# Gated delta and linear attention layer with routed mixture-of-experts feed-forward

A Trainium2 kernel in raw Bass, and a series of changes to it. Each change is traced through the code, then its result is given.

After the attention part, the kernel routes 288 tokens to 4 of 32 experts and works through the experts in 16 pairs per round, with 64 slots per expert and one to five rounds. In each loop iteration the tensor engine gathers tokens into `bank[3]` and `bank[4]`, runs the up and down projections in `bank[0]` to `bank[2]`, and scatters the previous pair's output through `bank[7]` and `bank[3]`. The vector engine builds the one-hot matrix `G` and its gate-weighted copy `GG`, computes the gated activation, fills `yT` and adds the scattered rows into `hT`. The scalar engine copies PSUM into `xeT`, `yr` and `S` and evaluates the sigmoid. The engines run separate streams ordered by counting semaphores, whose awaited values grow with the loop index.

## The inputs

The reference program's inputs, by name, type and shape:

~~~text
x_prompt: float32 [1, 256, 1024]
x_sample: float32 [8, 4, 1024]
state_gdn_conv: float32 [1, 8, 3, 1536]
state_gdn: float32 [1, 8, 4, 128, 128]
state_gla: float32 [1, 8, 4, 64, 128]
rms_mix_w: float32 [1, 1024]
w_in: float32 [1, 1024, 3608]
conv_w: float32 [1, 4, 1536]
gdn_a_log: float32 [1, 4]
gdn_dt_bias: float32 [1, 4]
gdn_norm_w: float32 [1, 128]
gla_gk_w: float32 [1, 16, 256]
gla_gk_b: float32 [1, 256]
gla_norm_w: float32 [1, 128]
w_out: float32 [1, 1024, 1024]
rms_ffn_w: float32 [1, 1024]
w_router: float32 [1, 1024, 32]
b_router: float32 [1, 32]
w_up: float32 [1, 32, 1024, 2048]
b_up: float32 [1, 32, 2048]
w_down: float32 [1, 32, 1024, 1024]
b_down: float32 [1, 32, 1024]
rms_final_w: float32 [1024]
~~~

## The kernel

This version passes the check below. Parts that the changes do not touch are left out, as marked.

~~~python
from contextlib import ExitStack
import concourse.bass as bass
from concourse import mybir
P = 128
F32 = mybir.dt.float32
I32 = mybir.dt.int32
ALU = mybir.AluOpType
ACT = mybir.ActivationFunctionType
AX_X = mybir.AxisListType.X
D = 1024
KT = D // P
SEQ, NB, NS = 256, 8, 4
SMP = NB * NS
T = SEQ + SMP
NTT = 3
TN = [P, P, SMP]
TO = [0, P, 2 * P]
H = 4
QK = 512
CH = 3 * QK
HEAD = 3
RAW = HEAD + SEQ + NB * (HEAD + NS)
CW = RAW - HEAD
LEVELS = 7
E_N, TOPK, FF = 32, 4, 1024
CAP = 64
PAIRS = E_N // 2
EPS = 1e-6
NEG = -3.0e38
C_Z, C_A, C_B = 1536, 2048, 2052
C_GQ, C_GV, C_GG, C_LR = 2056, 2568, 3080, 3592
def program(nc, a, o):
    ctx = ExitStack()
    with ctx:
        def sb(name, shape, dt=F32):
            return ctx.enter_context(nc.sbuf_tensor(name, shape, dt))
        def sem(name):
            return ctx.enter_context(nc.semaphore(name))
        bank = [ctx.enter_context(nc.psum_tensor(f"bank{i}", [P, 512], F32)) for i in range(8)]
        def cut(base, at, *shape):
            n = 1
            for s in shape:
                n *= s
            v = base[:, at:at + n]
            if len(shape) == 2:
                v = v.rearrange("p (a b) -> p a b", a=shape[0])
            if len(shape) == 3:
                v = v.rearrange("p (a b c) -> p a b c", a=shape[0], b=shape[1])
            return v
        UNIT = 4096
# ... lines 51 to 54 left out
        KQ = cut(ring, S3, 2, H, T)
# ... lines 56 to 58 left out
        AT = cut(ring, S3 + 4608, 2 * H, P)
        ATs = cut(ring, S3 + 5632, H, SMP)
        U = cut(ring, S3 + 5760, 2 * H, P)
# ... lines 62 to 64 left out
        Y = cut(ring, S3 + 8064, 2 * H, P)
# ... lines 66 to 74 left out
        AG = cut(ring, S3 + 8064, 2 * H, P)
# ... lines 76 to 89 left out
        xeT = cut(xb, 0, KT, P)
        yr = xb[:, D:2 * D]
        yT = cut(xb, 2 * D, KT, P)
        hT = sb("hT", [P, KT, T])
        zg = sb("zg", [P, KT, T])
        zf = zg[:].rearrange("p a b -> p (a b)")
        gu = cut(zf, 0, 2, 4, CAP)
        aT = cut(zf, 512, 8, CAP)
        sg = cut(zf, 1024, 4, CAP)
        G = cut(zf, 1280, 3, P)
        GG = cut(zf, 1664, 3, P)
# ... lines 101 to 122 left out
        S = bTf[:, 0:T]
# ... lines 124 to 170 left out
        names = """ld_x ld_vec ld_gate ld_cst ld_sm ld_bias ld_st ld_router w_in1 w_in2
# ... lines 172 to 180 left out
            st_ok p_csr csr_ok out_done ld_ffn ld_fin lg_ok tri_ok rnd_ok G_ok
            p_gat p_up p_yd p_ty p_sc p_S w_used gu_rd gu_ok act_ok
            yb_ok sc_ok xe_ok yr_ok S_ok sig_ok ld_w0 ld_w1 ld_w2 ld_w3
            ld_w4 ld_w5 st_out st_out2 pp_ok pos_next acc_ok gexp_ok gu_cl ta_ok
            bp_ok ss3_ok rs3_in rs3_ok p_fin fin_x y_fin""".split()
        WSLOT = [3, 4, 2, 1, 5, 0]
        INV = [(l, t) for l in range(1, LEVELS) for t in ((0, 1, 2) if l == 1 else (0, 1))]
# ... lines 188 to 198 left out
            def __init__(self, eng):
                self.eng, self.n = eng, {}
            def tick(self, ins, name):
                ins.then_inc(sems[name], 1)
                self.n[name] = self.n.get(name, 0) + 1
            def done(self, ins, name):
                self.tick(ins, name)
                self.eng.wait_ge(sems[name], self.n[name])
        def wait(eng, name, value):
            if value > 0:
                eng.wait_ge(sems[name], value)
        def bc(ap, *shape):
            return ap.broadcast_to(list(shape))
        def samples(ap):
            return ap.rearrange("p (b j) -> p b j", b=NB)
        def hx(ap):
            return ap.unsqueeze(2)
# ... lines 216 to 263 left out
            def load_unit(e, u):
                if u < 4:
                    src = up[e, :, 4 * (u % 2):4 * (u % 2) + 4, :, u // 2, :]
                    for kk in range(4):
                        dst = slot[WSLOT[u]][:, 1024 * kk:1024 * (kk + 1)].rearrange("p (g c) -> p g c", g=2)
                        i = sp.dma_start(dst, src[:, kk])
                        i.then_inc(sems[f"ld_w{u}"], 16)
                else:
                    src = dn[e, :, 4 * (u - 4):4 * (u - 4) + 4, :]
                    dst = slot[WSLOT[u]].rearrange("p (k n) -> p k n", k=4)
                    sp.dma_start(dst, src).then_inc(sems[f"ld_w{u}"], 16)
# ... lines 275 to 383 left out
        def _(pe):
            c = Count(pe)
            def turn(out, src, n):
                return pe.transpose(out, src, ident[0:n, 0:n])
# ... lines 388 to 404 left out
            def project(u):
                wait(pe, f"w_in{1 + u % 2}", 16 * (u // 2 + 1))
                w = slot[1 + u % 2].rearrange("p (k n) -> p k n", k=KT)
                for n in range(4):
                    at = 1 + 4 * u + n
                    wait(pe, "proj_ok", at - 3)
                    for k in range(KT):
                        i = pe.matmul(bank[at % 4][:, 0:T], w[:, k, n * P:(n + 1) * P], hT[:, k, :],
                                      start=k == 0, stop=k == KT - 1)
                    c.tick(i, "p_proj")
            def conv_rows(u):
                if u < 3:
                    wait(pe, "conv_ok", u + 1)
                else:
                    wait(pe, "proj_ok", 21)
                for t in range(NTT):
                    at = 3 * u + t
                    wait(pe, "convt_ok", at - 2)
                    for n in range(4):
                        i = turn(bank[4 + at % 3][0:TN[t], n * P:(n + 1) * P],
                                 convT[:, n, TO[t]:TO[t] + TN[t]], P)
                    c.tick(i, "p_convt")
# ... lines 427 to 429 left out
            for k in range(KT):
                i = pe.matmul(bank[0][0:80, 0:T], wsm[:, k, :], hT[:, k, :], start=k == 0, stop=k == KT - 1)
            c.tick(i, "p_proj")
            project(0)
# ... lines 434 to 512 left out
            def heads(b, lhs, rhs, name, n=P):
                for h in range(H):
                    i = pe.matmul(b[0:n, h * P:(h + 1) * P], lhs(h), rhs(h), start=True, stop=True)
                if name:
                    c.tick(i, name)
# ... lines 518 to 575 left out
            def gla_state(t):
                for h in range(H):
                    r = 64 * (h % 2)
                    i = pe.matmul(bank[4][r:r + 64, (h // 2) * P:(h // 2) * P + P], kdg[:, t, 64 * h:64 * h + 64],
                                  vgr(t, h), start=True, stop=True)
                c.tick(i, "p_gch")
# ... lines 582 to 614 left out
            for u in range(2):
                wait(pe, "w_out", 16 * (u + 1)) if u == 0 else wait(pe, "w_out2", 16)
                w = slot[2 - u].rearrange("p (k n) -> p k n", k=KT)
                for n in range(4):
                    at = 29 + 4 * u + n
                    wait(pe, "proj_ok", at - 3)
                    for k in range(KT):
                        i = pe.matmul(bank[at % 4][:, 0:T], w[:, k, n * P:(n + 1) * P], zg[:, k, :],
                                      start=k == 0, stop=k == KT - 1)
                    c.tick(i, "p_proj")
            for h in range(6):
                wait(pe, "kdm_ok", h + 1)
                b0 = (4, 6)[h % 2]
                wait(pe, "st_ok", h - 1)
                for b in range(NB):
                    ob_ = bank[b0 + b // 4]
                    cols = slice((b % 4) * P, (b % 4) * P + P)
                    if h < 4:
                        i = pe.matmul(ob_[:, cols], kdm[0:SMP, b, :], vn[0:SMP, 2, h * P:(h + 1) * P], start=True, stop=True)
                    else:
                        for r in range(2):
                            hh = 2 * (h - 4) + r
                            i = pe.matmul(ob_[64 * r:64 * r + 64, cols], kdm[0:SMP, b, 64 * r:64 * r + 64],
                                          vg[0:SMP, 2, hh * P:(hh + 1) * P], start=True, stop=True)
                c.tick(i, "p_up_s")
            wait(pe, "proj_ok", 37)
            wait(pe, "st_ok", 6)
            for t in range(NTT):
                for j in range(2):
                    at = 2 * t + j
                    wait(pe, "x2_ok", at - 3)
                    for n in range(4):
                        i = turn(bank[4 + at % 4][0:TN[t], n * P:(n + 1) * P], hT[:, 4 * j + n, TO[t]:TO[t] + TN[t]], P)
                    c.tick(i, "p_x2")
            wait(pe, "xn_ok", 3)
            for k in range(KT):
                wait(pe, "xnT_ok", k - 3)
                for t in range(NTT):
                    i = turn(bank[k % 4][:, TO[t]:TO[t] + TN[t]], ot[0:TN[t], t, k * P:(k + 1) * P], TN[t])
                c.tick(i, "p_xnT")
            wait(pe, "xnT_ok", 8)
            wait(pe, "ld_router", 32)
            for t in range(NTT):
                for k in range(KT):
                    i = pe.matmul(bank[4][0:TN[t], E_N * t:E_N * (t + 1)], hT[:, k, TO[t]:TO[t] + TN[t]], wr[:, k, :],
                                  start=k == 0, stop=k == KT - 1)
            c.tick(i, "p_lg")
            wait(pe, "route_ok", 1)
            wait(pe, "tri_ok", 2)
            sel = lambda t: selm[0:TN[t], E_N * t:E_N * (t + 1)]
            for t in range(NTT):
                for t2 in range(t + 1):
                    lhs = ones[0:TN[t2], 0:TN[t]] if t2 < t else tri[0:TN[t], 0:TN[t]]
                    pe.matmul(bank[5][0:TN[t], E_N * t:E_N * (t + 1)], lhs, sel(t2), start=t2 == 0, stop=t2 == t)
            for t in range(NTT):
                i = pe.matmul(bank[6][0:32, 0:E_N], ones[0:TN[t], 0:32], sel(t), start=t == 0, stop=t == NTT - 1)
            c.tick(i, "p_pos")
            def rows_of_y(w):
                pe.wait_ge(sems["yb_ok"], w * 2)
                pe.wait_ge(sems["yr_ok"], w * 2)
                for j in range(2):
                    for n in range(4):
                        i = turn(bank[5 + j][:, n * P:(n + 1) * P], yT[:, 4 * j + n, :], P)
                    i.then_inc(sems["p_ty"], 1)
            def scatter(w):
                pe.wait_ge(sems["yr_ok"], w * 2 + 2)
                for d in range(KT):
                    if d >= 2:
                        pe.wait_ge(sems["sc_ok"], w * 8 + (d - 1))
                    pe.matmul(bank[(7, 3)[d % 2]][:, 0:T], yr[:, d * P:(d + 1) * P], S, start=True, stop=True).then_inc(sems["p_sc"], 1)
            def up_half(i, q, hf):
                for kh in range(2):
                    u = 2 * hf + kh
                    pe.wait_ge(sems[f"ld_w{u}"], i * 128 + 64 * (q + 1))
                    w = slot[WSLOT[u]].rearrange("p (k n) -> p k n", k=4)
                    for n in range(8):
                        for kk in range(4):
                            k = 4 * kh + kk
                            last = pe.matmul(bank[hf][:, n * CAP:(n + 1) * CAP], w[:, kk, n * P:(n + 1) * P],
                                             xeT[:, k, q * CAP:(q + 1) * CAP], start=n == 0 and k == 0, stop=k == KT - 1,
                                             skip_group_check=True)
                    if kh == 0:
                        last.then_inc(sems["w_used"], 1)
                    else:
                        last.then_inc(sems["p_up"], 1)
            def down(i, q):
                for hf in range(2):
                    u = 4 + hf
                    pe.wait_ge(sems["act_ok"], i * 4 + (2 * q + hf + 1))
                    pe.wait_ge(sems[f"ld_w{u}"], i * 32 + 16 * (q + 1))
                    w = slot[WSLOT[u]].rearrange("p (k n) -> p k n", k=4)
                    for kk in range(4):
                        k = 4 * hf + kk
                        for n in range(8):
                            last = pe.matmul(bank[2][:, n * CAP:(n + 1) * CAP], w[:, kk, n * P:(n + 1) * P], aT[:, k, :],
                                             start=n == 0 and k == 0, stop=k == KT - 1, skip_group_check=True)
                    if hf == 0:
                        last.then_inc(sems["w_used"], 1)
                    else:
                        last.then_inc(sems["p_yd"], 1)
            wait(pe, "rnd_ok", 1)
            wait(pe, "acc_ok", 1)
            rounds = pe.value_load(rnd[0:1, 0:1], min_val=1, max_val=5)
            with pe.Fori(0, rounds * PAIRS) as i:
                pe.wait_ge(sems["G_ok"], i * 2 + 1)
                pe.wait_ge(sems["sc_ok"], i * 8)
                pe.wait_ge(sems["S_ok"], i)
                for j in range(2):
                    for n in range(4):
                        d = 4 * j + n
                        for t in range(NTT):
                            last = pe.matmul(bank[3 + j][:, n * P:(n + 1) * P], ot[0:TN[t], t, d * P:(d + 1) * P], G[0:TN[t], t, :],
                                             start=t == 0, stop=t == NTT - 1)
                    last.then_inc(sems["p_gat"], 1)
                pe.wait_ge(sems["xe_ok"], i * 2 + 2)
                up_half(i, 0, 0)
                rows_of_y(i)
                up_half(i, 0, 1)
                scatter(i)
                pe.wait_ge(sems["G_ok"], i * 2 + 2)
                for t in range(NTT):
                    last = turn(bank[4][:, TO[t]:TO[t] + TN[t]], GG[0:TN[t], t, :], TN[t])
                last.then_inc(sems["p_S"], 1)
                down(i, 0)
                up_half(i, 1, 0)
                up_half(i, 1, 1)
                pe.wait_ge(sems["yb_ok"], i * 2 + 1)
                down(i, 1)
            total = rounds * PAIRS
            pe.wait_ge(sems["S_ok"], total)
            pe.wait_ge(sems["sc_ok"], total * 8)
            rows_of_y(total)
            scatter(total)
            pe.wait_ge(sems["sc_ok"], total * 8 + 8)
            for t in range(NTT):
                for j in range(2):
                    at = 2 * t + j
                    wait(pe, "fin_x", at - 3)
                    for n in range(4):
                        i = turn(bank[at % 4][0:TN[t], n * P:(n + 1) * P], hT[:, 4 * j + n, TO[t]:TO[t] + TN[t]], P)
                    c.tick(i, "p_fin")
        @block.vector
        def _(v):
            c = Count(v)
            v.memset(wsm[:, :, 4:32], 0.0)
            c.done(v.memset(wsm[:, :, 36:64], 0.0), "v_step")
            v.memset(ss[:], 1.0)
            v.memset(ss8[:], 1.0)
            v.memset(mhalf[:], -0.5)
            v.memset(gb[:], 0.0)
            v.memset(resets[:], 1.0)
            c.done(v.memset(gt[:], 0.0), "v_step")
            c.done(v.memset(resets[:, 0:SEQ:P], 0.0), "v_step")
            c.done(v.memset(resets[:, SEQ:T:NS], 0.0), "v_step")
            c.done(v.memset(rst[:], 1.0), "rst_in")
            wait(v, "ss_ok", 3)
            c.done(v.tensor_scalar(rst[:], ss[:], 1.0 / D, EPS, ALU.mult, ALU.add), "rst_in")
            wait(v, "rst_ok", 1)
            for t in range(NTT):
                n = TN[t]
                c.done(v.tensor_scalar(xt[0:n, t, :], xt[0:n, t, :], rst[0:n, t:t + 1], None, ALU.mult), "h_ok")
            wait(v, "p_vec", 1)
            c.done(v.tensor_copy(vecT[:], bank[7][:, 0:60]), "vec_ok")
            for k in range(KT):
                wait(v, "p_hT", k + 1)
                c.done(v.tensor_scalar(hT[:, k, :], bank[k % 4][:, 0:T], vecT[:, k:k + 1], None, ALU.mult), "hT_ok")
            wait(v, "p_cT", 1)
            c.done(v.tensor_copy(cT[:].rearrange("p a b -> p (a b)"), bank[4][:, 0:288]), "cT_ok")
            wait(v, "p_bias", 1)
            c.done(v.tensor_copy(biasT[:, 0:4, :].rearrange("p a b -> p (a b)"), bank[5][:]), "bias_ok")
            c.done(v.tensor_copy(biasT[:, 4:6, :].rearrange("p a b -> p (a b)"), bank[6][:, 0:256]), "bias_ok")
            wait(v, "proj_ok", 1)
            wait(v, "ld_gate", 48)
            c.done(v.tensor_scalar(gtmp[0:4, 0, :], sm[0:4, :], gate2[:, 1:2], None, ALU.add), "v_step")
            c.tick(v.scalar_tensor_tensor(out=gtmp[0:4, 1, :], in0=gtmp[0:4, 0, :], scalar=-1.0, in1=gtmp[0:4, 0, :],
                                          op0=ALU.mult, op1=ALU.max), "gate_x")
            def conv(u):
                wait(v, "proj_ok", 1 + 4 * (u + 1))
                hist = cT[:, 4 * u:4 * u + 4, :]
                c.done(v.memset(raw[:, :, 0:HEAD], 0.0), "v_step")
                for n in range(4):
                    c.done(v.tensor_copy(samples(raw[:, n, HEAD + SEQ:RAW])[:, :, 0:HEAD], samples(hist[:, n, :])), "v_step")
                for i in range(4):
                    for n in range(4):
                        w = vecT[:, 8 + 12 * i + 4 * u + n:9 + 12 * i + 4 * u + n]
                        if i == 0:
                            c.done(v.tensor_scalar(ce[:, n, 0:CW], raw[:, n, 0:CW], w, None, ALU.mult), "v_step")
                        else:
                            c.done(v.scalar_tensor_tensor(out=ce[:, n, 0:CW], in0=raw[:, n, i:i + CW], scalar=w,
                                                          in1=ce[:, n, 0:CW], op0=ALU.mult, op1=ALU.add), "v_step")
                c.tick(v.memset(ss[:, 0:1], 1.0), "conv_lin")
                wait(v, "conv_sig", u + 1)
# ... lines 807 to 813 left out
            def rows(u):
                for t in range(NTT):
                    at = 3 * u + t
                    wait(v, "p_convt", at + 1)
                    dst = qkv[0:TN[t], t, QK * u:QK * (u + 1)] if u < 3 else vg[0:TN[t], t, :]
                    c.done(v.tensor_copy(dst, bank[4 + at % 3][0:TN[t], :]), "convt_ok")
# ... lines 820 to 874 left out
            def hd(ap):
                return ap.rearrange("p (a d) -> p a d", d=P)
# ... lines 877 to 934 left out
            def col(ap, n):
                return bc(ap.unsqueeze(2), n, H, P)
# ... lines 937 to 981 left out
            def gather(k):
                wait(v, "p_glvl", k + 1)
                m = mone[:] if k == 0 else mu[:, k - 1, :]
                for r in range(2):
                    dst = AG[:].rearrange("p (q r) i -> p q r i", r=2)[:, :, r, :]
                    i = v.copy_predicated(dst, bc(m.unsqueeze(1), P, 4, P), bank[2 * (k % 2) + r][:].rearrange("p (q i) -> p q i", q=4))
                if k < 3:
                    for r in range(2):
                        dst = AGs[0:SMP].rearrange("p (q r) i -> p q r i", r=2)[:, :, r, :]
                        i = v.copy_predicated(dst, bc(m[0:SMP, 0:SMP].unsqueeze(1), SMP, 2, SMP),
                                              bank[4 + r][0:SMP, 0:2 * SMP].rearrange("p (q i) -> p q i", q=2))
                c.done(i, "ag_ok")
# ... lines 994 to 1045 left out
                for k in range(2):
                    st = sgs[:, 4 * k:4 * k + 4, h, :] if h < 4 else sls[:, h - 4, 4 * k:4 * k + 4, :]
                    i = v.tensor_tensor(st, st, bank[(4, 6)[h % 2] + k][:].rearrange("p (b d) -> p b d", b=4), ALU.add)
                c.done(i, "st_ok")
            wait(v, "x_again", 32)
            for t in range(NTT):
                for j in range(2):
                    at = 2 * t + j
                    wait(v, "p_x2", at + 1)
                    d = x2[0:TN[t], t, 512 * j:512 * (j + 1)]
                    c.done(v.tensor_tensor(d, d, bank[4 + at % 4][0:TN[t], :], ALU.add), "x2_ok")
            wait(v, "ss2_ok", 3)
            c.done(v.tensor_scalar(rst[:], ss[:], 1.0 / D, EPS, ALU.mult, ALU.add), "rs2_in")
            wait(v, "rst_ok", 2)
            wait(v, "ld_ffn", 16)
            for t in range(NTT):
                n = TN[t]
                c.done(v.scalar_tensor_tensor(out=ot[0:n, t, :], in0=x2[0:n, t, :], scalar=rst[0:n, t:t + 1], in1=wbc[0:n], op0=ALU.mult, op1=ALU.mult), "xn_ok")
            v.memset(lg[:], 0.0)
            v.memset(r32[:], 1.0)
            c.done(v.memset(selm[:], 0.0), "v_step")
            c.done(v.memset(r32[:, 0:3 * E_N:E_N], 0.0), "v_step")
            wait(v, "p_lg", 1)
            for t in range(NTT):
                n = TN[t]
                c.done(v.tensor_tensor(lg[0:n, E_N * t:E_N * (t + 1)], bank[4][0:n, E_N * t:E_N * (t + 1)], brt[0:n], ALU.add), "lg_ok")
            for t in range(NTT):
                c.done(v.max(m8[:, t, :], lg[:, E_N * t:E_N * (t + 1)]), "v_step")
            e3 = lambda ap: ap[:].rearrange("p (t e) -> p t e", t=3)
            c3 = lambda ap: bc(ap, P, 3, E_N)
            m1, m4 = m8[:, :, 0:1], m8[:, :, 3:4]
            c.done(v.tensor_tensor(e3(gates), e3(lg), c3(m1), ALU.subtract), "lg_ok")
            c.done(v.tensor_tensor(e3(gts), e3(lg), c3(m4), ALU.is_gt), "v_step")
            c.done(v.tensor_tensor(e3(eqs), e3(lg), c3(m4), ALU.is_equal), "v_step")
            c.done(v.tensor_reduce(ndd[:], e3(gts), AX_X, ALU.add), "v_step")
            c.done(v.tensor_scalar(ndd[:], ndd[:], -1.0, float(TOPK), ALU.mult, ALU.add), "v_step")
            c.done(v.tensor_tensor_scan(pre[:], r32[:], eqs[:], 0.0, ALU.mult, ALU.add), "v_step")
            c.done(v.tensor_tensor(e3(pre), e3(pre), c3(ndd[:].unsqueeze(2)), ALU.is_le), "v_step")
            c.done(v.tensor_tensor(eqs[:], eqs[:], pre[:], ALU.mult), "v_step")
            c.done(v.tensor_tensor(selm[:], gts[:], eqs[:], ALU.add), "route_ok")
            wait(v, "gexp_ok", 1)
            c.done(v.tensor_tensor(gates[:], gates[:], selm[:], ALU.mult), "v_step")
            c.done(v.tensor_reduce(den[:], e3(gates), AX_X, ALU.add), "v_step")
            c.done(v.reciprocal(den[:], den[:]), "v_step")
            c.done(v.tensor_tensor(e3(gates), e3(gates), c3(den[:].unsqueeze(2)), ALU.mult), "v_step")
            c.done(v.memset(posm[:], 0.0), "v_step")
            wait(v, "p_pos", 1)
            for t in range(NTT):
                n = TN[t]
                cols = slice(E_N * t, E_N * (t + 1))
                c.done(v.scalar_tensor_tensor(out=posm[0:n, cols], in0=bank[5][0:n, cols], scalar=1.0, in1=selm[0:n, cols], op0=ALU.add, op1=ALU.mult), "v_step")
            c.done(v.tensor_scalar(posm[:], posm[:], -1.0, None, ALU.add), "v_step")
            c.done(v.tensor_reduce(cnt[0:1, 0:1], bank[6][0:1, 0:E_N], AX_X, ALU.max), "v_step")
            for k in range(4):
                c.done(v.tensor_scalar(cgt[0:1, k:k + 1], cnt[0:1, 0:1], float(CAP * (k + 1)), None, ALU.is_gt), "v_step")
            c.done(v.tensor_reduce(cnt[0:1, 1:2], cgt[0:1, :], AX_X, ALU.add), "v_step")
            c.done(v.tensor_scalar(cnt[0:1, 1:2], cnt[0:1, 1:2], 1.0, None, ALU.add), "v_step")
            c.done(v.tensor_copy(rnd[:], cnt[0:1, 1:2]), "rnd_ok")
            v.memset(hT[:], 0.0)
            v.memset(yT, 0.0)
            c.done(v.memset(S, 0.0), "acc_ok")
            rounds = v.value_load(rnd[0:1, 0:1], min_val=1, max_val=5)
            bflat = biasT[:].rearrange("p a b -> p (a b)")
            def swiglu(i, q, hf):
                at = 2 * q + hf + 1
                v.wait_ge(sems["p_up"], i * 4 + at)
                v.tensor_tensor(gu, bank[hf][:].rearrange("p (g j c) -> p g j c", g=2, j=4),
                                bc(bup[:, q, :, hf, :].unsqueeze(3), P, 2, 4, CAP), ALU.add).then_inc(sems["gu_rd"], 1)
                v.wait_ge(sems["gu_rd"], i * 4 + at)
                v.tensor_scalar(gu[:, 0], gu[:, 0], 7.0, None, ALU.min).then_inc(sems["gu_ok"], 1)
                v.tensor_scalar(gu[:, 1], gu[:, 1], 7.0, -7.0, ALU.min, ALU.max).then_inc(sems["gu_cl"], 1)
                v.wait_ge(sems["gu_ok"], i * 4 + at)
                v.wait_ge(sems["gu_cl"], i * 4 + at)
                v.scalar_tensor_tensor(out=ta, in0=gu[:, 1], scalar=1.0, in1=gu[:, 0], op0=ALU.add, op1=ALU.mult).then_inc(sems["ta_ok"], 1)
                v.wait_ge(sems["ta_ok"], i * 4 + at)
                v.wait_ge(sems["sig_ok"], i * 4 + at)
                v.tensor_tensor(aT[:, 4 * hf:4 * hf + 4, :], ta, sg, ALU.mult).then_inc(sems["act_ok"], 1)
                v.wait_ge(sems["act_ok"], i * 4 + at)
            def gain(w):
                for d in range(KT):
                    v.wait_ge(sems["p_sc"], w * 8 + (d + 1))
                    v.tensor_tensor(hT[:, d, :], hT[:, d, :], bank[(7, 3)[d % 2]][:, 0:T], ALU.add).then_inc(sems["sc_ok"], 1)
            def out_rows(i, q):
                v.wait_ge(sems["p_yd"], i * 2 + (q + 1))
                v.tensor_tensor(yT[:, :, CAP * q:CAP * (q + 1)], bank[2][:].rearrange("p (n c) -> p n c", n=8),
                                bc(bdn[:, q, :].unsqueeze(2), P, 8, CAP), ALU.add).then_inc(sems["yb_ok"], 1)
                v.wait_ge(sems["yb_ok"], i * 2 + (q + 1))
            pos3 = posm[:].rearrange("p (t e) -> p t e", t=3)
            gat3 = gates[:].rearrange("p (t e) -> p t e", t=3)
            two = lambda ap: ap.rearrange("p (q c) -> p q c", q=2)
            wait(v, "tri_ok", 2)
            with v.Fori(0, rounds) as r:
                with v.Fori(0, PAIRS) as p:
                    i = r * PAIRS + p
                    v.tensor_copy(bup[:].rearrange("p q g h j -> p (q g h j)"), bflat[:, bass.ds(p * 32, 32)]).then_inc(sems["bp_ok"], 1)
                    v.tensor_copy(bdn[:].rearrange("p q n -> p (q n)"), bflat[:, bass.ds(p * 16 + 512, 16)]).then_inc(sems["bp_ok"], 1)
                    v.tensor_copy(pp[:], pos3[:, :, bass.ds(p * 2, 2)]).then_inc(sems["pp_ok"], 1)
                    v.tensor_copy(gp2[:], gat3[:, :, bass.ds(p * 2, 2)]).then_inc(sems["pp_ok"], 1)
                    v.wait_ge(sems["bp_ok"], i * 2 + 2)
                    v.wait_ge(sems["pp_ok"], i * 2 + 2)
                    v.wait_ge(sems["p_S"], i)
                    for t in range(NTT):
                        n = TN[t]
                        last = v.tensor_tensor(two(G[0:n, t, :]), bc(slots_io[0:n].unsqueeze(1), n, 2, CAP), bc(pp[0:n, t, :].unsqueeze(2), n, 2, CAP), ALU.is_equal)
                    last.then_inc(sems["G_ok"], 1)
                    v.wait_ge(sems["G_ok"], i * 2 + 1)
                    for t in range(NTT):
                        n = TN[t]
                        last = v.tensor_tensor(two(GG[0:n, t, :]), two(G[0:n, t, :]), bc(gp2[0:n, t, :].unsqueeze(2), n, 2, CAP), ALU.mult)
                    last.then_inc(sems["G_ok"], 1)
                    swiglu(i, 0, 0)
                    gain(i)
                    swiglu(i, 0, 1)
                    out_rows(i, 0)
                    swiglu(i, 1, 0)
                    swiglu(i, 1, 1)
                    out_rows(i, 1)
                v.tensor_scalar(posm[:], posm[:], float(CAP), None, ALU.subtract).then_inc(sems["pos_next"], 1)
                v.wait_ge(sems["pos_next"], r + 1)
            total = rounds * PAIRS
            gain(total)
            for t in range(NTT):
                n = TN[t]
                for j in range(2):
                    at = 2 * t + j
                    wait(v, "p_fin", at + 1)
                    d = x2[0:n, t, 512 * j:512 * (j + 1)]
                    c.done(v.tensor_tensor(d, d, bank[at % 4][0:n, :], ALU.add), "fin_x")
            wait(v, "ss3_ok", 3)
            c.done(v.tensor_scalar(rst[:], ss[:], 1.0 / D, EPS, ALU.mult, ALU.add), "rs3_in")
            wait(v, "rs3_ok", 1)
            wait(v, "ld_fin", 16)
            for t in range(NTT):
                n = TN[t]
                c.tick(v.scalar_tensor_tensor(out=x2[0:n, t, :], in0=x2[0:n, t, :], scalar=rst[0:n, t:t + 1], in1=wbc[0:n], op0=ALU.mult, op1=ALU.mult), "y_fin")
        @block.scalar
        def _(act):
            c = Count(act)
            wait(act, "ld_x", 32)
            wait(act, "v_step", 2)
            for t in range(NTT):
                n = TN[t]
                c.done(act.activation(ot[0:n, t, :], xt[0:n, t, :], ACT.Square, accum_out=ss[0:n, t:t + 1]), "ss_ok")
            def land(at, n_mm=1):
                wait(act, "p_proj", at + 1)
                return bank[at % 4]
            b = land(0)
            c.done(act.copy(sm[:], b[0:80, 0:T]), "proj_ok")
            wait(act, "gate_x", 1)
            c.done(act.activation(gtmp[0:4, 1, :], gtmp[0:4, 1, :], ACT.Exp, scale=-1.0), "gate_e")
            c.done(act.activation(gtmp[32:36, 0, :], sm[32:36, :], ACT.Exp, scale=-1.0), "gate_e")
            c.done(act.activation(gate2[:, 2:3], gate2[:, 0:1], ACT.Exp), "gate_e")
            c.done(act.activation(gtmp[0:4, 1, :], gtmp[0:4, 1, :], ACT.Ln, bias=1.0), "gate_l")
            for u in range(3):
                wait(act, "conv_ok", u)
                wait(act, "cs_ok", u)
                for n in range(4):
                    at = 1 + 4 * u + n
                    b = land(at)
# ... lines 1205 to 1240 left out
            for t in range(NTT):
                wait(act, "di_ok", t + 1)
                c.tick(act.activation(Dtt[t], Dtt[t], ACT.Exp), "dexp_ok")
            wait(act, "di_ok", 4)
            c.tick(act.activation(egl[:], egl[:], ACT.Exp), "dexp_ok")
            wait(act, "out_done", 32)
            for k, (l, t) in enumerate(INV):
                n = TN[t]
                wait(act, "p_y", k + 1)
                c.tick(act.copy(Yt[t], bank[(0, 3, 7)[t]][0:n, 0:H * n].rearrange("p (h i) -> p h i", h=H)), "y_ok")
            wait(act, "p_smp", 1)
            c.done(act.copy(skT[:].rearrange("p a b -> p (a b)"), bank[7][:, 0:256]), "smk_ok")
            for l in range(LEVELS):
                n = T if l < 2 else SEQ
                wait(act, "g_abs", l + 1)
                c.tick(act.activation(gE[:, :, 0:n], gE[:, :, 0:n], ACT.Exp), "g_exp")
            wait(act, "g_lvl", LEVELS)
            c.tick(act.activation(gE, bT, ACT.Exp), "ebl_ok")
            c.done(act.copy(ebl[:, :, 2:10], bT[:, :, SEQ + NS - 1:T:NS]), "gt_exp")
            c.done(act.activation(ebl[:], ebl[:], ACT.Exp), "ebl_ok")
            wait(act, "g_abs", LEVELS + 2)
            c.tick(act.activation(gE, gE, ACT.Exp), "ebl_ok")
            wait(act, "p_gkd", 1)
            for t in range(NTT):
                n = TN[t]
                c.tick(act.copy(kdg[0:n, t, :], bank[t][0:n, 0:256]), "kdg_ok")
            wait(act, "p_gs", 1)
            for r in range(2):
                c.tick(act.copy(skT[:, r, 0:64], bank[r][:, 0:64]), "gsT_ok")
            for n in range(8):
                at = 29 + n
                b = land(at)
                c.tick(act.copy(hT[:, n, :], b[:, 0:T]), "proj_ok")
            for t in range(NTT):
                n = TN[t]
                wait(act, "x2_ok", 2 * t + 2)
                c.tick(act.activation(zf[0:n, 0:D], x2[0:n, t, :], ACT.Square, accum_out=ss[0:n, t:t + 1]), "ss2_ok")
                wait(act, "ss2_ok", t + 1)
            for k in range(KT):
                wait(act, "p_xnT", k + 1)
                c.tick(act.copy(hT[:, k, :], bank[k % 4][:, 0:T]), "xnT_ok")
            wait(act, "lg_ok", 4)
            c.tick(act.activation(gates[:], gates[:], ACT.Exp), "gexp_ok")
            wait(act, "rnd_ok", 1)
            rounds = act.value_load(rnd[0:1, 0:1], min_val=1, max_val=5)
            def sigmoid(i, at):
                act.wait_ge(sems["gu_ok"], i * 4 + at)
                act.activation(sg, gu[:, 0], ACT.Sigmoid, scale=1.702).then_inc(sems["sig_ok"], 1)
            def y_rows(w):
                for j in range(2):
                    act.wait_ge(sems["p_ty"], w * 2 + (j + 1))
                    act.copy(yr[:, 512 * j:512 * (j + 1)], bank[5 + j][:]).then_inc(sems["yr_ok"], 1)
            with act.Fori(0, rounds * PAIRS) as i:
                for j in range(2):
                    act.wait_ge(sems["p_gat"], i * 2 + (j + 1))
                    act.copy(xeT[:, 4 * j:4 * j + 4, :].rearrange("p a b -> p (a b)"), bank[3 + j][:]).then_inc(sems["xe_ok"], 1)
                sigmoid(i, 1)
                y_rows(i)
                act.wait_ge(sems["p_S"], i + 1)
                act.copy(S, bank[4][:, 0:T]).then_inc(sems["S_ok"], 1)
                sigmoid(i, 2)
                sigmoid(i, 3)
                sigmoid(i, 4)
            y_rows(rounds * PAIRS)
            for t in range(NTT):
                n = TN[t]
                wait(act, "fin_x", 2 * t + 2)
                c.tick(act.activation(zf[0:n, 0:D], x2[0:n, t, :], ACT.Square, accum_out=ss[0:n, t:t + 1]), "ss3_ok")
                wait(act, "ss3_ok", t + 1)
_INS = ["x_prompt", "x_sample", "state_gdn_conv", "state_gdn", "state_gla", "rms_mix_w", "w_in", "conv_w",
        "gdn_a_log", "gdn_dt_bias", "gdn_norm_w", "gla_gk_w", "gla_gk_b", "gla_norm_w", "w_out", "rms_ffn_w",
        "w_router", "b_router", "w_up", "b_up", "w_down", "b_down", "rms_final_w"]
_OUTS = [(1, 256, 1024), (8, 4, 1024), (1, 1, 3, 1536), (1, 1, 4, 128, 128), (1, 1, 4, 64, 128),
         (1, 8, 3, 1536), (1, 8, 4, 128, 128), (1, 8, 4, 64, 128)]
def kernel(**inputs):
    import numpy as _np
    import concourse.bacc as _bacc
    from concourse import mybir as _mybir
    from concourse.bass_utils import run_bass_kernel_spmd as _run
    nc = _bacc.Bacc("TRN2", target_bir_lowering=False, num_devices=1)
    arrays, args = {}, {}
    for name in _INS:
        x = _np.ascontiguousarray(inputs[name])
        arrays[f"in_{name}"] = x
        args[name] = nc.dram_tensor(f"in_{name}", x.shape, _mybir.dt.from_np(x.dtype), kind="ExternalInput").ap()
    outs = [nc.dram_tensor(f"out_{i}", s, _mybir.dt.float32, kind="ExternalOutput").ap() for i, s in enumerate(_OUTS)]
    program(nc, args, outs)
    r = _run(nc, [arrays], core_ids=[0])
    return tuple(r.results[0][f"out_{i}"] for i in range(len(_OUTS)))
~~~

## The check

Each version is built for the chip and then run in the instruction-level simulator with its race detector on. The run must end, and the outputs must be finite and agree with the reference within bounds. A version can fail by a data race (a PSUM bank conflict among them), a semaphore race, a deadlock, NaN or inf, wrong values, a read of memory that it has not written, or a refusal by the build. The simulator fills memory that was never written with NaN and refuses most reads of bytes that still belong to an earlier tile.

## Change 1, to the kernel above

~~~diff
--- before.py
+++ after.py
@@ -670,17 +670,17 @@
                 i = pe.matmul(bank[6][0:32, 0:E_N], ones[0:TN[t], 0:32], sel(t), start=t == 0, stop=t == NTT - 1)
             c.tick(i, "p_pos")
             def rows_of_y(w):
-                pe.wait_ge(sems["yb_ok"], w * 2)
-                pe.wait_ge(sems["yr_ok"], w * 2)
+                pe.wait_ge(sems["yb_ok"], w * 2 + 1)
+                pe.wait_ge(sems["yr_ok"], w * 2 + 1)
                 for j in range(2):
                     for n in range(4):
                         i = turn(bank[5 + j][:, n * P:(n + 1) * P], yT[:, 4 * j + n, :], P)
                     i.then_inc(sems["p_ty"], 1)
             def scatter(w):
-                pe.wait_ge(sems["yr_ok"], w * 2 + 2)
+                pe.wait_ge(sems["yr_ok"], w * 2 + 3)
                 for d in range(KT):
                     if d >= 2:
-                        pe.wait_ge(sems["sc_ok"], w * 8 + (d - 1))
+                        pe.wait_ge(sems["sc_ok"], w * 8 + d)
                     pe.matmul(bank[(7, 3)[d % 2]][:, 0:T], yr[:, d * P:(d + 1) * P], S, start=True, stop=True).then_inc(sems["p_sc"], 1)
             def up_half(i, q, hf):
                 for kh in range(2):
@@ -713,12 +713,12 @@
                     else:
                         last.then_inc(sems["p_yd"], 1)
             wait(pe, "rnd_ok", 1)
-            wait(pe, "acc_ok", 1)
+            wait(pe, "p_S", 1)
             rounds = pe.value_load(rnd[0:1, 0:1], min_val=1, max_val=5)
             with pe.Fori(0, rounds * PAIRS) as i:
                 pe.wait_ge(sems["G_ok"], i * 2 + 1)
-                pe.wait_ge(sems["sc_ok"], i * 8)
-                pe.wait_ge(sems["S_ok"], i)
+                pe.wait_ge(sems["sc_ok"], i * 8 + 1)
+                pe.wait_ge(sems["S_ok"], i + 1)
                 for j in range(2):
                     for n in range(4):
                         d = 4 * j + n
@@ -738,14 +738,14 @@
                 down(i, 0)
                 up_half(i, 1, 0)
                 up_half(i, 1, 1)
-                pe.wait_ge(sems["yb_ok"], i * 2 + 1)
+                pe.wait_ge(sems["yb_ok"], i * 2 + 2)
                 down(i, 1)
             total = rounds * PAIRS
-            pe.wait_ge(sems["S_ok"], total)
-            pe.wait_ge(sems["sc_ok"], total * 8)
+            pe.wait_ge(sems["S_ok"], total + 1)
+            pe.wait_ge(sems["sc_ok"], total * 8 + 1)
             rows_of_y(total)
             scatter(total)
-            pe.wait_ge(sems["sc_ok"], total * 8 + 8)
+            pe.wait_ge(sems["sc_ok"], total * 8 + 9)
             for t in range(NTT):
                 for j in range(2):
                     at = 2 * t + j
@@ -1101,9 +1101,11 @@
             c.done(v.tensor_reduce(cnt[0:1, 1:2], cgt[0:1, :], AX_X, ALU.add), "v_step")
             c.done(v.tensor_scalar(cnt[0:1, 1:2], cnt[0:1, 1:2], 1.0, None, ALU.add), "v_step")
             c.done(v.tensor_copy(rnd[:], cnt[0:1, 1:2]), "rnd_ok")
-            v.memset(hT[:], 0.0)
-            v.memset(yT, 0.0)
-            c.done(v.memset(S, 0.0), "acc_ok")
+            v.memset(hT[:], 0.0).then_inc(sems["sc_ok"], 1)
+            v.memset(yT, 0.0).then_inc(sems["yb_ok"], 1)
+            v.memset(S, 0.0).then_inc(sems["S_ok"], 1)
+            v.memset(yr, 0.0).then_inc(sems["yr_ok"], 1)
+            c.done(v.memset(gu, 0.0), "p_S")
             rounds = v.value_load(rnd[0:1, 0:1], min_val=1, max_val=5)
             bflat = biasT[:].rearrange("p a b -> p (a b)")
             def swiglu(i, q, hf):
@@ -1129,7 +1131,7 @@
                 v.wait_ge(sems["p_yd"], i * 2 + (q + 1))
                 v.tensor_tensor(yT[:, :, CAP * q:CAP * (q + 1)], bank[2][:].rearrange("p (n c) -> p n c", n=8),
                                 bc(bdn[:, q, :].unsqueeze(2), P, 8, CAP), ALU.add).then_inc(sems["yb_ok"], 1)
-                v.wait_ge(sems["yb_ok"], i * 2 + (q + 1))
+                v.wait_ge(sems["yb_ok"], i * 2 + (q + 2))
             pos3 = posm[:].rearrange("p (t e) -> p t e", t=3)
             gat3 = gates[:].rearrange("p (t e) -> p t e", t=3)
             two = lambda ap: ap.rearrange("p (q c) -> p q c", q=2)
@@ -1143,7 +1145,7 @@
                     v.tensor_copy(gp2[:], gat3[:, :, bass.ds(p * 2, 2)]).then_inc(sems["pp_ok"], 1)
                     v.wait_ge(sems["bp_ok"], i * 2 + 2)
                     v.wait_ge(sems["pp_ok"], i * 2 + 2)
-                    v.wait_ge(sems["p_S"], i)
+                    v.wait_ge(sems["p_S"], i + 1)
                     for t in range(NTT):
                         n = TN[t]
                         last = v.tensor_tensor(two(G[0:n, t, :]), bc(slots_io[0:n].unsqueeze(1), n, 2, CAP), bc(pp[0:n, t, :].unsqueeze(2), n, 2, CAP), ALU.is_equal)
@@ -1296,7 +1298,7 @@
                     act.copy(xeT[:, 4 * j:4 * j + 4, :].rearrange("p a b -> p (a b)"), bank[3 + j][:]).then_inc(sems["xe_ok"], 1)
                 sigmoid(i, 1)
                 y_rows(i)
-                act.wait_ge(sems["p_S"], i + 1)
+                act.wait_ge(sems["p_S"], i + 2)
                 act.copy(S, bank[4][:, 0:T]).then_inc(sems["S_ok"], 1)
                 sigmoid(i, 2)
                 sigmoid(i, 3)
~~~

The change drops `acc_ok`, lets vector memsets of `hT`, `yT`, `S`, `yr` and `gu` add one to `sc_ok`, `yb_ok`, `S_ok`, `yr_ok` and `p_S`, and raises waits on these semaphores by one. Two things are to be checked: whether every wait on these five semaphores counts the extra increment, and whether the vector increments of `S_ok`, `yr_ok` and `p_S` are ordered before those of the other engines.

The memsets add one each: `hT` to `sc_ok`, `yT` to `yb_ok`, `S` to `S_ok`, `yr` to `yr_ok`, `gu` to `p_S`. At the top of iteration `i`, eight adds per earlier `gain` bring `sc_ok` to 8i + 1, and the earlier copies bring `S_ok` to i + 1, as awaited. `rows_of_y(w)` awaits 2w + 1 on both its semaphores. `scatter(w)` awaits 2w + 3, one memset plus 2w + 2 copies, and 8w + d, one memset, 8w old adds and d − 1 new ones. The later `yb_ok` waits, the `p_S` waits and the three waits built on `total` carry the same extra one.

The tensor engine passes `wait(pe, "p_S", 1)` before its first transposes of `GG` add to `p_S`. It passes `S_ok` at 1 in iteration 0, while the first scalar copy into `S` needs `p_S` at 2. `rows_of_y(0)` passes `yr_ok` at 1 before it raises `p_ty`, which the first copy into `yr` awaits. Each memset's increment therefore comes first, and no other engine's increment can stand in for it.

Verdict: it passes the check.

Result: the version passed the check.

## Change 2, on top of change 1

~~~diff
--- before.py
+++ after.py
@@ -738,14 +738,14 @@
                 down(i, 0)
                 up_half(i, 1, 0)
                 up_half(i, 1, 1)
-                pe.wait_ge(sems["yb_ok"], i * 2 + 2)
+                pe.wait_ge(sems["yb_ok"], i * 2 + 1)
                 down(i, 1)
             total = rounds * PAIRS
-            pe.wait_ge(sems["S_ok"], total + 1)
-            pe.wait_ge(sems["sc_ok"], total * 8 + 1)
+            pe.wait_ge(sems["S_ok"], total)
+            pe.wait_ge(sems["sc_ok"], total * 8)
             rows_of_y(total)
             scatter(total)
-            pe.wait_ge(sems["sc_ok"], total * 8 + 9)
+            pe.wait_ge(sems["sc_ok"], total * 8 + 8)
             for t in range(NTT):
                 for j in range(2):
                     at = 2 * t + j
~~~

The change lowers by one the tensor engine's `yb_ok` wait before `down(i, 1)` and its `S_ok` and `sc_ok` waits after the loop. Two things are to be checked: whether `out_rows(i, 0)` has read `bank[2]` before `down(i, 1)` writes it, and whether the last add of `gain(total)` has read `bank[3]` and written `hT[:, 7, :]` before the final transposes use them.

Earlier iterations and the memset leave `yb_ok` at 2i + 1, so the lowered wait passes without `out_rows(i, 0)`. `down(i, 1)` then awaits `act_ok` at 4i + 3, which `swiglu(i, 1, 0)` raises. On the vector engine that call follows `out_rows(i, 0)`, whose closing wait for 2i + 2 on `yb_ok` passes only when the add that reads `bank[2]` has completed. The first place holds.

`sc_ok` receives 1 from the memset, 8 per iteration and 8 from `gain(total)`, ending at `total * 8 + 9`. The wait for `total * 8 + 8` passes after the adds for `d` 0 to 6. The eighth add reads `bank[3]` and writes `hT[:, 7, :]`. For `at` 0 to 3, `wait(pe, "fin_x", at - 3)` waits for nothing. At `at` 1 the fourth transpose reads the first 128 columns of `hT[:, 7, :]`, with nothing ordering it after that add's write: a data race.

`bank[3]` is a second fault, since the group at `at` 3 writes it unordered with the add's read. That group comes later in the tensor engine's stream, so the race on `hT` is met first.

Verdict: it fails with a data race.

Result: the version failed with a data race.

~~~text
RaceCondition: Single-core race (core 0)
READ(hT) without proper synchronization with prior op WRITE(hT) which is DVE instruction #1043, but this READ is only synchronized with DVE instructions through #1042.
Prior Instruction I-3311 : DVE TensorTensor wait:S[p_sc]>=R[DVE_tmp_3308] out=[dt.float32@hT_set+2016:[[2304, 128], [1, 288]]] in=[dt.float32@hT_set+2016:[[2304, 128], [1, 288]], dt.float32@bank3_set:[[512, 128], [1, 288]]] op=AluOpType.add  update:S[sc_ok]++1
Current Instruction I-2239 :  PE Matmult out=[dt.float32@bank1_set+384:[[512, 128], [1, 128]]] in=[dt.float32@ident_set:[[128, 128], [1, 128]], dt.float32@hT_set+2016:[[2304, 128], [1, 128]]] start_tensor_calc=True stop_tensor_calc=True is_transpose=True tile_size=(128, 128) tile_position=(0, 0)  update:S[p_fin]++1
~~~

## Change 3, on top of change 1

~~~diff
--- before.py
+++ after.py
@@ -1298,7 +1298,7 @@
                     act.copy(xeT[:, 4 * j:4 * j + 4, :].rearrange("p a b -> p (a b)"), bank[3 + j][:]).then_inc(sems["xe_ok"], 1)
                 sigmoid(i, 1)
                 y_rows(i)
-                act.wait_ge(sems["p_S"], i + 2)
+                act.wait_ge(sems["p_S"], i + 1)
                 act.copy(S, bank[4][:, 0:T]).then_inc(sems["S_ok"], 1)
                 sigmoid(i, 2)
                 sigmoid(i, 3)
~~~

The change lowers the scalar engine's wait on `p_S` before its copy of `bank[4]` into `S` from `i + 2` to `i + 1`. Two things are to be checked: whether the transposes of `GG` for iteration `i` have filled `bank[4]` before the copy reads it, and whether the matmuls of `scatter(i)` have finished reading `S` before the copy overwrites it.

`p_S` gets one from the `gu` memset and one per iteration from the last transpose of `GG`. Before iteration `i`'s transposes it can already stand at i + 1, which in iteration 0 is the memset alone. The scalar engine reaches the copy after `y_rows(i)`, which needs only `rows_of_y(i)`. On the tensor engine `up_half(i, 0, 1)`, `scatter(i)` and the transposes all come after that. `bank[4]` can still hold the gather product, so `S` would receive the wrong matrix.

`scatter(i)` starts on `yr_ok` at 2i + 3, reached by the second copy of `y_rows(i)`. The copy into `S` is the next scalar instruction, and `yr_ok` does not cover it. `S_ok` at the loop top counts the memset and the `i` earlier copies only. The first scatter matmul, into `bank[7]`, therefore reads `S` unordered with the copy's write: a data race.

The `bank[4]` fault shows later. The copy's read is ordered after the gather by `p_gat`, and the transposes that conflict with it follow all eight scatter matmuls.

Verdict: it fails with a data race.

Result: the version failed with a data race.

~~~text
RaceCondition: Single-core race (core 0)
READ(bT) without proper synchronization with prior op WRITE(bT) which is Activation instruction #133, but this READ is only synchronized with Activation instructions through #132.
Prior Instruction I-3635 : ACT TensorCopy wait:S[p_S]>=R[Activation_tmp_3632] out=[dt.float32@bT_set:[[576, 128], [1, 288]]] in=[dt.float32@bank4_set:[[512, 128], [1, 288]]]  update:S[S_ok]++1
Current Instruction I-1859 :  PE Matmult wait:S[yr_ok]>=R[PE_tmp_1856] out=[dt.float32@bank7_set:[[512, 128], [1, 288]]] in=[dt.float32@bT_set:[[576, 128], [1, 288]], dt.float32@xb_set+1024:[[3072, 128], [1, 128]]] start_tensor_calc=True stop_tensor_calc=True tile_size=(128, 128) tile_position=(0, 0)  update:S[p_sc]++1
~~~

## Change 4, on top of change 1

~~~diff
--- before.py
+++ after.py
@@ -717,8 +717,8 @@
             rounds = pe.value_load(rnd[0:1, 0:1], min_val=1, max_val=5)
             with pe.Fori(0, rounds * PAIRS) as i:
                 pe.wait_ge(sems["G_ok"], i * 2 + 1)
-                pe.wait_ge(sems["sc_ok"], i * 8 + 1)
-                pe.wait_ge(sems["S_ok"], i + 1)
+                pe.wait_ge(sems["sc_ok"], i * 8)
+                pe.wait_ge(sems["S_ok"], i)
                 for j in range(2):
                     for n in range(4):
                         d = 4 * j + n
~~~

The change lowers by one the tensor engine's waits on `sc_ok` and `S_ok` at the top of its loop body. Two things are to be checked: whether the last add of the previous `gain` has read `bank[3]` before the gather matmuls write it, and whether the scalar engine's previous copy into `S` has read `bank[4]` before those matmuls write it.

`sc_ok` at 8i counts the memset, all adds of `gain` before i − 1, and the adds for `d` 0 to 6 of `gain(i - 1)`. The add for `d` 7, which reads `bank[3]`, is not counted. The wait just above asks for `G_ok` at 2i + 1, raised by the last `is_equal` of iteration `i`. On the vector engine that instruction follows `gain(i - 1)`, three `swiglu` calls and two `out_rows` calls. The Trainium skill, "PSUM — Partial Sum Buffer", states that the VectorE and ScalarE queues are strict FIFO. The add is therefore over when `G_ok` reaches 2i + 1.

`S_ok` at `i` counts the memset and the copies through iteration i − 2. After its copy out of `bank[4]` in iteration i − 1, the scalar engine's strict FIFO runs three sigmoids. `swiglu(i - 1, 0, 1)` awaits `sig_ok` at 4(i − 1) + 2 and `swiglu(i - 1, 1, 1)` awaits it at 4i. Both stand before the `is_equal` that raises `G_ok`, so the gather matmuls find `bank[4]` already read and `scatter(i)` finds `S` already written. In iteration 0 there is no earlier add or copy to protect, and `wait(pe, "p_S", 1)` puts the memset of `S` before `scatter(0)`.

Verdict: it passes the check.

Result: the version passed the check.

## Change 5, on top of change 1

~~~diff
--- before.py
+++ after.py
@@ -1131,7 +1131,7 @@
                 v.wait_ge(sems["p_yd"], i * 2 + (q + 1))
                 v.tensor_tensor(yT[:, :, CAP * q:CAP * (q + 1)], bank[2][:].rearrange("p (n c) -> p n c", n=8),
                                 bc(bdn[:, q, :].unsqueeze(2), P, 8, CAP), ALU.add).then_inc(sems["yb_ok"], 1)
-                v.wait_ge(sems["yb_ok"], i * 2 + (q + 2))
+                v.wait_ge(sems["yb_ok"], i * 2 + (q + 1))
             pos3 = posm[:].rearrange("p (t e) -> p t e", t=3)
             gat3 = gates[:].rearrange("p (t e) -> p t e", t=3)
             two = lambda ap: ap.rearrange("p (q c) -> p q c", q=2)
~~~

The change lowers the vector engine's wait on `yb_ok` at the end of `out_rows` from `i * 2 + (q + 2)` to `i * 2 + (q + 1)`. Two things are to be checked: whether the add in `out_rows(i, 1)` has read `bdn` before the next iteration's copy overwrites it, and whether each half of `yT` is written before `rows_of_y` transposes it.

Before the add of `out_rows(i, q)`, the memset and the earlier adds have brought `yb_ok` to 2i + q + 1. The lowered closing wait asks for exactly that, so it passes without the add just issued. With `q` equal to 1 that add reads `bdn[:, 1, :]`. The next trip of the inner loop issues the copy into `bup` and then the copy that overwrites all of `bdn`. The vector engine's next waits, on `bp_ok` and `pp_ok`, stand below these copies. Nothing makes the write of `bdn` wait for the add's completion, and the race detector counts this as a data race.

On a chip the `bup` copy runs between the two. The Trainium skill, "VectorE: DVE Perf Modes", reports that one intervening op removed the stale same-engine reads it measured, so harm to the bytes is unlikely there.

At the second place, `rows_of_y(i + 1)` awaits `yb_ok` at 2i + 3, the memset plus 2i + 2 adds. Both halves of `yT` are counted there, so that place holds.

Verdict: it fails with a data race.

Result: the version failed with a data race.

~~~text
RaceCondition: Single-core race (core 0)
WRITE(bdn) without proper synchronization with prior op READ(bdn) which is DVE instruction #434, but this WRITE is only synchronized with DVE instructions through #433.
Prior Instruction I-3268 : DVE TensorTensor wait:S[p_yd]>=R[DVE_tmp_3156] out=[dt.float32@xb_set+2112:[[3072, 128], [128, 8], [1, 64]]] in=[dt.float32@bank2_set:[[512, 128], [1, 512]], dt.float32@bdn_set+8:[[16, 128], [1, 8], [0, 64]]] op=AluOpType.add  update:S[yb_ok]++1
Current Instruction I-3125 : DVE TensorCopy out=[dt.float32@bdn_set:[[16, 128], [1, 16]]] in=[dt.float32@biasT_set:R[DVE_tmp_3132][[768, 128], [1, 16]]]  update:S[bp_ok]++1
~~~

## Change 6, on top of change 1

~~~diff
--- before.py
+++ after.py
@@ -1145,7 +1145,7 @@
                     v.tensor_copy(gp2[:], gat3[:, :, bass.ds(p * 2, 2)]).then_inc(sems["pp_ok"], 1)
                     v.wait_ge(sems["bp_ok"], i * 2 + 2)
                     v.wait_ge(sems["pp_ok"], i * 2 + 2)
-                    v.wait_ge(sems["p_S"], i + 1)
+                    v.wait_ge(sems["p_S"], i)
                     for t in range(NTT):
                         n = TN[t]
                         last = v.tensor_tensor(two(G[0:n, t, :]), bc(slots_io[0:n].unsqueeze(1), n, 2, CAP), bc(pp[0:n, t, :].unsqueeze(2), n, 2, CAP), ALU.is_equal)
~~~

The change lowers the vector engine's wait on `p_S` before it builds `G` from `i + 1` to `i`. Two things are to be checked: whether the previous iteration's transposes have finished reading `GG` before the vector engine overwrites it, and whether the previous iteration's gather matmuls have finished reading `G` before the `is_equal` instructions overwrite it.

`p_S` at `i` counts the `gu` memset and the transposes of iterations 0 to i − 2, so those of iteration i − 1 are not counted. On the tensor engine they precede `down(i - 1, 0)`, which raises `p_yd` to 2i − 1, and `down(i - 1, 1)`, which raises it to 2i. The two `out_rows` calls of iteration i − 1 await those values before the vector engine reaches iteration `i`. The Trainium skill, "TensorE: Matmul & The Clock Gate", states that matmuls start and complete in program order, and that a transpose is a matmul. The reads of `GG` are therefore over before its overwrite.

The gather matmuls of iteration i − 1 raise `p_gat` twice, the last time to 2i. The scalar engine awaits each and raises `xe_ok` to 2i, which the tensor engine awaits before `up_half(i - 1, 0, 0)`. That half raises `p_up` to 4(i − 1) + 1, awaited by `swiglu(i - 1, 0, 0)`. This chain closes the reads of `G` before the next `is_equal`. In iteration 0 no earlier transpose or gather of the loop exists.

Verdict: it passes the check.

Result: the version passed the check.
